# A change to a kernel

A Trainium2 kernel in Tile. Each change is traced through the code before it is run; then its result is given, and at the end why.

## The inputs

From the reference program:

~~~python
D_MODEL = 1024
BATCH = 1
SEQ = 512
DEPTH = 1
DEC_BATCH = 8
DEC_SEQ = 1
PAST_LEN = 256
PAGE_SIZE = 128
HEAD_DIM = 64
DN_HEADS = 8
NSA_HEADS = 8
NSA_KV_HEADS = 2
NSA_GROUP = NSA_HEADS // NSA_KV_HEADS
DN_WIDTH = DN_HEADS * HEAD_DIM
NSA_WIDTH = NSA_HEADS * HEAD_DIM
MIX_WIDTH = DN_WIDTH + NSA_WIDTH
CONV_WIDTH = 4
DN_CONV_DIM = 3 * DN_WIDTH
DN_CHUNK = 64
CMP_BLOCK = 64
SEL_BLOCK = 64
TOP_N = 16
N_LOCAL_BLOCKS = 2
WINDOW = 512
CMP_HIDDEN = 128
Q_BLOCK = 128
NSA_KV_KINDS = 6
MEM_LEN = 256
MEM_HEADS = 4
MEM_HEAD_DIM = D_MODEL // MEM_HEADS
D_FF = 4 * D_MODEL
RMS_EPS = 1e-6
FORCE_SCORE = 1e3
NEG_INF = -1e30
ATTN_SCALE = HEAD_DIM ** -0.5
OFF_DN_QKV = 0
OFF_DN_Z = OFF_DN_QKV + DN_CONV_DIM
OFF_DN_B = OFF_DN_Z + DN_WIDTH
OFF_DN_A = OFF_DN_B + DN_HEADS
OFF_NSA_Q = OFF_DN_A + DN_HEADS
OFF_NSA_KV = OFF_NSA_Q + NSA_WIDTH
OFF_NSA_G = OFF_NSA_KV + NSA_KV_KINDS * NSA_KV_HEADS * HEAD_DIM
IN_COLS = OFF_NSA_G + 3 * NSA_HEADS
~~~

The reference program's inputs, by name, type and shape:

~~~text
x_prompt: float32 [1, 512, 1024]
x_sample: float32 [8, 1, 1024]
mem_prompt: float32 [1, 256, 1024]
cache_nsa_kv: float32 [1, 20, 128, 4, 2, 64]
cache_win_kv: float32 [1, 8, 256, 2, 2, 64]
cache_mem_kv: float32 [1, 8, 256, 2, 4, 256]
state_dn_conv: float32 [1, 8, 3, 1536]
state_dn_rec: float32 [1, 8, 8, 64, 64]
page_table: int32 [8, 2]
ln_mix: float32 [1, 1024]
w_in: float32 [1, 1024, 3368]
dn_conv_w: float32 [1, 4, 1536]
dn_a_log: float32 [1, 8]
dn_dt_bias: float32 [1, 8]
dn_norm: float32 [1, 64]
cmp_pe: float32 [1, 2, 64, 64]
cmp_w1: float32 [1, 2, 4096, 128]
cmp_b1: float32 [1, 2, 128]
cmp_w2: float32 [1, 2, 128, 64]
w_out: float32 [1, 1024, 1024]
ln_mem: float32 [1, 1024]
ln_memkv: float32 [1, 1024]
w_mem_q: float32 [1, 1024, 1024]
w_mem_kv: float32 [1, 1024, 2048]
w_mem_o: float32 [1, 1024, 1024]
ln_ffn: float32 [1, 1024]
w_up: float32 [1, 1024, 4096]
w_down: float32 [1, 4096, 1024]
ln_final: float32 [1024]
~~~

## The kernel

This version passes the check below. Parts that the changes do not touch are left out, as marked.

~~~python
from contextlib import ExitStack
import numpy as np
import concourse.bass as bass
from concourse import mybir
F32 = mybir.dt.float32
F32R = mybir.dt.float32r
BF16 = mybir.dt.bfloat16
I32 = mybir.dt.int32
AF = mybir.ActivationFunctionType
ALU = mybir.AluOpType
AX = mybir.AxisListType
TILE = dict(schedule_with_timeline_sim=True)
# ... lines 13 to 21 left out
def constants():
    c = np.zeros((128, C_COLS), np.float32)
    p = np.arange(128)[:, None]
    f = np.arange(128)[None, :]
# ... lines 26 to 29 left out
    c[:, C_CAU:C_CAU + 128] = np.where(f <= p, 0.0, NEG)
    c[:, C_I64:C_I64 + 64] = p % 64 == f[:, :64]
    q = p + 128 * np.arange(4)[None, :]
    ok = (64 * (np.arange(8) + 1) - 1)[None, None, :] <= q[:, :, None]
    c[:, C_CMPM:C_CMPM + 32] = ok.reshape(128, 32)
    c[:, C_CMPA:C_CMPA + 32] = np.where(ok, 0.0, NEG).reshape(128, 32)
    c[:64, C_HB:C_HB + 8] = p[:64] // 8 == np.arange(8)[None, :]
    c[:64, C_XB:C_XB + 8] = np.where(p[:64] // 8 == np.arange(8)[None, :], 0.0, NEG)
    c[:64, C_XC:C_XC + 32] = np.where(p[:64] // 8 == np.arange(32)[None, :] // 4, 0.0, NEG)
    c[:, C_PP] = np.arange(128)
# ... lines 40 to 47 left out
def win_columns():
    q0, k0, v0, z0, kv0 = 0, 512, 1024, 1536, 2576
    tiles = []
    for nm, base in (("k", k0), ("q", q0), ("v", v0)):
        tiles += [(f"{nm}{j}", dims(base + 128 * j)) for j in range(4)]
    tiles += [("ck", dims(kv0)), ("cv", dims(kv0 + 128)), ("sk", dims(kv0 + 256)), ("wk", dims(kv0 + 512)), ("sv", dims(kv0 + 384)), ("wv", dims(kv0 + 640))]
    for r in range(4):
        tiles.append((f"nq{r}", dims(2064 + 64 * r, 64) + dims(2064 + 64 * (r + 4), 64)))
    tiles += [(f"z{j}", dims(z0 + 128 * j)) for j in range(4)]
    return tiles
# ... lines 58 to 64 left out
def layout(i):
    a = {k: np.asarray(v) for k, v in i.items()}
    def fm(x):
        return x.T.reshape(8, 128, -1).transpose(1, 0, 2)
    def panels(w):
        k, n = w.shape
        return w.reshape(k // 1024, 8, 128, n // 128, 128).transpose(0, 3, 2, 1, 4)
    o = {"consts": constants()}
    xp, xs = a["x_prompt"][0], a["x_sample"][:, 0]
    o["xa"] = fm(xp[:256])
    o["xb"] = fm(np.concatenate([xp[256:], xs], 0))
    o["xm"] = fm(a["mem_prompt"][0])
    w = a["w_in"][0]
    o["w_in"] = np.stack([panels(w[:, c])[0, 0] for _, c in win_columns()])
    o["w_bag"] = w[:, bag_columns()].reshape(8, 128, 40).transpose(1, 0, 2)
    wo = a["w_out"][0]
    rows = list(range(512))
    for h in nsa_heads():
        rows += dims(512 + 64 * h, 64)
    o["w_out"] = panels(wo[rows])[0]
    o["w_mq"] = panels(a["w_mem_q"][0])[0]
    o["w_mo"] = panels(a["w_mem_o"][0])[0]
    o["w_mk"] = panels(a["w_mem_kv"][0][:, :1024])[0]
    o["w_mv"] = a["w_mem_kv"][0][:, 1024:].reshape(4, 2, 128, 2, 512).transpose(3, 0, 2, 1, 4)
    o["w_up"] = panels(a["w_up"][0])[0]
    o["w_dn"] = panels(a["w_down"][0])
# ... lines 91 to 94 left out
    al = np.tile(a["dn_a_log"][0][None, :], (128, 4))
    dt = np.tile(a["dn_dt_bias"][0][None, :], (128, 4))
    o["small"] = np.concatenate(
        g + [a["cmp_b1"][0].T, np.concatenate([dnn, dnn])[:, None], cw, cs, al, dt], 1)
# ... lines 99 to 102 left out
    npg = pages.shape[0]
# ... lines 104 to 106 left out
    o["pages"] = np.concatenate([cmp_, skt, sv], 1)
    o["page_table"] = np.tile(a["page_table"].reshape(1, 16), (128, 1))
    win = a["cache_win_kv"][0]
    o["wkt"] = win[:, :, 0].transpose(2, 3, 0, 1).reshape(128, 8, 256)
    o["wv"] = win[:, :, 1].reshape(8, 2, 128, 128).transpose(2, 0, 1, 3)
# ... lines 112 to 116 left out
    return {k: np.ascontiguousarray(v) for k, v in o.items()}
# ... lines 118 to 122 left out
def unlayout(r):
    y = np.concatenate([r["ya"], r["yb"]], 2).transpose(2, 1, 0).reshape(520, 1024)
    kv = r["kvp"].reshape(6, 2, 64, 520).transpose(3, 0, 1, 2)
    win_s = np.concatenate([r["win_s"].reshape(8, 255, 2, 2, 64), kv[512:, 4:][:, None]], 1)[None]
# ... lines 127 to 131 left out
    out = (
        y[:512].reshape(1, 512, 1024), y[512:].reshape(8, 1, 1024),
        kv[:512, :4].reshape(1, 1, 512, 4, 2, 64), kv[:512, 4:].reshape(1, 1, 512, 2, 2, 64),
        np.concatenate([mk, mv], 1).reshape(1, 1, 256, 2, 4, 256),
        cv[:3].reshape(1, 1, 3, 1536), rp,
        kv[512:, :4].reshape(1, 8, 1, 4, 2, 64), win_s,
        np.concatenate([cs, cv[3:].reshape(8, 1, 1536)], 1).reshape(1, 8, 3, 1536),
        r["rec_s"].transpose(2, 1, 0, 3).reshape(1, 8, 8, 64, 64),
    )
    return tuple(np.ascontiguousarray(x) for x in out)
class Build:
    def __init__(self, tc, I, O, dbg=None):
        self.tc, self.nc, self.I, self.O, self.dbg = tc, tc.nc, I, O, dbg
# ... lines 145 to 148 left out
    def mm(self, out, lhsT, rhs, start=True, stop=True):
        self.nc.tensor.matmul(out, lhsT, rhs, start=start, stop=stop, skip_group_check=True)
    def copy(self, out, in_):
        self.flip ^= 1
        if self.flip:
            self.nc.scalar.copy(out, in_)
        else:
            self.nc.vector.tensor_copy(out, in_)
    def transpose(self, out, in_):
        k = in_.shape[0]
        self.nc.tensor.transpose(out, in_, self.ident[:k, :k])
    def psum(self, tag):
        t = self.ps.tile([128, 512], F32, tag=tag, name=f"ps_{tag}", bufs=1 if tag in "om" else 2)
        return t
    def split(self, hi, lo, x):
        self.nc.scalar.copy(hi, x)
        self.nc.vector.tensor_tensor(lo, x, hi.bitcast(F32), op=ALU.subtract)
    def panel(self, src):
# ... lines 167 to 174 stand in the diff
    def mm3(self, out, ahi, alo, bhi, blo, start, stop):
        self.mm(out, ahi, bhi, start=start, stop=False)
        self.mm(out, ahi, blo, start=False, stop=False)
        self.mm(out, alo, bhi, start=False, stop=stop)
    def gemm(self, w, x, n, k0=8):
        hi, lo = w
        ps = self.psum("g")
        m = hi.shape[2]
# ... lines 183 to 189 stand in the diff
        ws = [(j, self.panel(panels[j])) for j in js]
        for h in range(2):
            for j, w in ws:
                done(j, h, self.gemm(w, xs[h], HN[h]))
    def ssq(self, acc, c, x, n, eng=None):
        nc = self.nc
        eng = eng or nc.gpsimd
        if c == 0:
            nc.scalar.activation(acc[:, :n], x, AF.Square)
# ... lines 199 to 201 left out
        eng.tensor_tensor(acc[:, :n], acc[:, :n], sq[:, :n], op=ALU.add)
    def rstd(self, acc, n, tag="t"):
        nc = self.nc
        ps = self.psum(tag)
        self.mm(ps[:, :n], self.ones[:], acc[:, :n])
# ... lines 207 to 210 left out
    def normed(self, x, n, r, gain, hi, lo):
        nc = self.nc
        for c in range(8):
            y = self.tp.tile([128, 264], F32, tag="xn", name="xn", bufs=3)
# ... lines 215 to 217 left out
            self.split(hi[:, c, :], lo[:, c, :], y[:, :n])
# ... lines 219 to 222 left out
    def run(self):
        tc, nc, I = self.tc, self.nc, self.I
        with ExitStack() as es:
            pool = lambda **k: es.enter_context(tc.tile_pool(**k))
            self.cp = pool(name="cp", bufs=1)
            self.xp = pool(name="xp", bufs=1)
            self.xnp = pool(name="xnp", bufs=1)
            self.wp = pool(name="wp", bufs=3)
            self.tp = pool(name="tp", bufs=2)
            self.ps = pool(name="ps", bufs=2, space=bass.MemoryType.PSUM)
            self.dp = pool(name="dp", bufs=1, space=bass.MemoryType.DRAM)
            self.setup()
            self.mixers()
            self.rest()
    def setup(self):
        nc, I, cp = self.nc, self.I, self.cp
# ... lines 239 to 241 left out
        for c in range(0, 8, 2):
            nc.sync.dma_start(self.xh[0][:, c:c + 2, :], I["xa"][:, c:c + 2, :])
        small = self.small = cp.tile([128, S_COLS], F32, name="small")
        nc.sync.dma_start(small[:], I["small"])
        for c in range(0, 8, 4):
            nc.sync.dma_start(self.xh[1][:, c:c + 4, :], I["xb"][:, c:c + 4, :])
        cst = self.cst = cp.tile([128, C_COLS], F32, name="cst")
        nc.sync.dma_start(cst[:], I["consts"])
# ... lines 250 to 259 left out
        self.xn = []
        for h in range(2):
            n = HN[h]
            acc = self.tp.tile([128, 264], F32, tag="ssq", name="ssq")
            for c in range(8):
                self.ssq(acc, c, self.xh[h][:, c, :], n, nc.vector)
            r = self.rstd(acc, n)
            hl = self.xhl(h)
            self.normed(self.xh[h], n, r, 0, *hl)
            self.xn.append(hl)
    def mixers(self):
        tc, nc, I, O = self.tc, self.nc, self.I, self.O
        with ExitStack() as es:
# ... lines 273 to 276 left out
            tiles = win_columns()
            names = [n for n, _ in tiles]
            panels = [I["w_in"][j] for j in range(len(tiles))]
            self.alloc_dn()
            self.zs = self.mp.tile([128, 4, 8], F32, name="zs")
            self.nq = self.mp.tile([128, 4, 520], F32, name="nq")
            self.nk = {b: self.mp.tile([128, 520], F32, name=f"nk{b}") for b in ("s", "w")}
            self.nv = {b: self.mp.tile([128, 4, 128], F32, name=f"nv{b}") for b in ("s", "w")}
            self.vnew = {b: self.mp.tile([8, 128], F32, name=f"vn{b}") for b in ("s", "w")}
            def done(j, h, ps):
                n = names[j]
                if n == "bag":
                    self.bag(h, ps)
                elif n in ("ck", "cv"):
                    self.cmp_tile("ck cv".split().index(n), h, ps)
                elif n[0] in "kqv" and n[1].isdigit():
                    self.dn_tile(n[0], int(n[1]), h, ps)
                elif n[0] == "z":
                    self.z_tile(int(n[1]), h, ps)
                elif n[:2] == "nq":
                    r = int(n[2])
                    t0 = 256 * h
                    nc.scalar.activation(self.nq[:, r, t0:t0 + HN[h]], ps, AF.Copy, scale=0.125)
                else:
# ... lines 301 to 309 stand in the diff
            self.cmp_hidden(0)
            self.cmp_blocks(1)
            run("q0", "q1")
            run("q2", "q3")
            self.dn_mats()
            self.dn_solve()
            self.cmp_hidden(1)
            run("v0", "v1")
            run("v2", "v3")
            run("sk", "wk")
            run("sv", "wv")
            self.dn_samples()
            run("nq0", "nq1")
# ... lines 323 to 336 stand in the diff
        pg = mp.tile([128, 16], I32, name="pg")
        nc.sync.dma_start(pg[:], I["page_table"])
        self.idx = mp.tile([128, 16], I32, name="idx")
        nc.vector.tensor_scalar(self.idx[:], pg[:], 128.0, self.cst[:, C_PP:C_PP + 1], op0=ALU.mult, op1=ALU.add)
        self.w2 = mp.tile([128, 2, 64], F32, name="w2")
        nc.sync.dma_start(self.w2[:], I["w2"])
    def gather(self, out, k, off):
        self.nc.gpsimd.indirect_dma_start(
            out=out, out_offset=None, in_=self.I["pages"],
            in_offset=bass.IndirectOffsetOnAxis(ap=self.idx[:, k:k + 1], axis=0), element_offset=off)
    def cmp_tile(self, kind, h, ps):
        t0 = 256 * h
        if h == 0:
            self.kvt = getattr(self, "kvt", {})
            self.kvt[kind] = self.ap.tile([128, 520], F32, tag="kv", name="kv")
        self.copy(self.kvt[kind][:, t0:t0 + HN[h]], ps)
# ... lines 353 to 356 left out
    def cmp_blocks(self, kind):
        nc = self.nc
        kv = self.kvt[kind]
        G = self.G = self.xp.tile([128, 81, 32], F32, tag="x", name="G")
        src = kv[:, 0:512].rearrange("p (b k r) -> p b k r", b=8, r=2)
        for g in range(2):
            for par in range(2):
                self.copy(G[64 * par:64 * par + 64, 8 * g:8 * g + 8, :], src[64 * g:64 * g + 64, :, :, par])
        nc.gpsimd.dma_start(G[:, 16, :], self.I["pe"][kind])
        for k in range(16):
            self.gather(G[:, 17 + 4 * k:21 + 4 * k, :].rearrange("p a b -> p (a b)"), k, 128 * kind)
    def cmp_hidden(self, kind):
        nc, mp, ap, G = self.nc, self.mp, self.ap, self.G
        ps1 = self.psum("m")
        for q in range(4):
            w = self.wp.tile([128, 8, 128], F32, tag="raw", name="w1", bufs=2)
            nc.sync.dma_start(w[:], self.I["w1"][kind, q])
# ... lines 374 to 382 left out
        if kind == 0:
# ... lines 384 to 388 left out
            for g in range(2):
                p = slice(64 * g, 64 * g + 64)
# ... lines 391 to 405 left out
    def kv_tile(self, n, h, ps):
        nc, ap = self.nc, self.ap
        t0 = 256 * h
        br = n[0]
        kind = {"sk": 2, "sv": 3, "wk": 4, "wv": 5}[n]
        if n[1] == "k":
            dst = self.nk[br]
        else:
            if h == 0:
                self.kvt[kind] = ap.tile([128, 520], F32, tag="kv", name="kv")
            dst = self.kvt[kind]
        self.copy(dst[:, t0:t0 + HN[h]], ps)
# ... lines 418 to 420 left out
        if n[1] == "v":
# ... lines 422 to 424 left out
            self.copy(self.nv[br][:].rearrange("p c f -> p (c f)"), pt[:])
            pt = self.psum("t")
            self.transpose(pt[0:8, 0:128], dst[:, 512:520])
            self.copy(self.vnew[br][:], pt[0:8, 0:128])
# ... lines 429 to 434 left out
    def decay(self, out, x, dt, al, shape):
        nc = self.nc
        y = self.mp.tile(shape, F32, name=f"dy{shape[0]}")
        l = self.mp.tile(shape, F32, name=f"dl{shape[0]}")
# ... lines 439 to 441 left out
        nc.scalar.activation(l[:], l[:], AF.Ln, bias=self.eps[:shape[0], 1:2])
# ... lines 443 to 445 left out
    def bag(self, h, ps):
        nc, mp, sm = self.nc, self.mp, self.small
        if h == 0:
            self.bt = self.ap.tile([128, 520], F32, tag="pre", name="bt", bufs=3)[0:40]
        bt = self.bt
        self.copy(bt[:, 256 * h:256 * h + HN[h]], ps)
# ... lines 452 to 477 left out
        self.be = mp.tile([128, 2, 32], F32, name="be")
# ... lines 479 to 488 left out
    def alloc_dn(self):
        mp = self.mp
        self.qk = [mp.tile([128, 2, 2, 512], F32, tag=f"qk{i}", name=f"qk{i}") for i in range(2)]
        self.vt = mp.tile([128, 4, 512], F32, name="vt")
        self.kt = mp.tile([128, 4, 512], F32, name="kt")
        self.P = mp.tile([128, 4, 8, 128], F32, name="P")
# ... lines 495 to 500 left out
    def dn_tile(self, kind, j, h, ps):
        nc, ap, sm = self.nc, self.ap, self.small
        ct = {"q": 0, "k": 4, "v": 8}[kind] + j
        if h == 0:
            self.pre = getattr(self, "pre", {})
            pre = self.pre[ct] = ap.tile([128, 515], F32, tag="pre", name="pre", bufs=3)
            nc.gpsimd.memset(pre[:, 0:3], 0.0)
            nc.scalar.copy(pre[:, 3:259], ps)
            return
        pre = self.pre.pop(ct)
        nc.scalar.copy(pre[:, 259:515], ps[:, 0:256])
        nc.scalar.copy(self.cv[:, ct, 3:11], ps[:, 256:264])
        nc.gpsimd.tensor_copy(self.cv[:, ct, 0:3], pre[:, 512:515])
        acc = ap.tile([128, 512], F32, tag="acc", name="acc")
        w = lambda i: sm[:, S_CW + 4 * ct + i:S_CW + 4 * ct + i + 1]
        nc.scalar.activation(acc[:], pre[:, 0:512], AF.Copy, scale=w(0))
        for i in range(1, 4):
            nc.vector.scalar_tensor_tensor(acc[:], pre[:, i:i + 512], w(i), acc[:], op0=ALU.mult, op1=ALU.add)
        s = ap.tile([128, 512], F32, tag="sgm", name="sgm")
        nc.vector.tensor_scalar(s[:], acc[:], -43.0, None, op0=ALU.max)
        self.silu_gate(s[:], None)
        nc.gpsimd.tensor_tensor(acc[:], acc[:], s[:], op=ALU.mult)
        if kind == "v":
            src = acc[:]
        else:
            nc.scalar.activation(s[:], acc[:], AF.Square)
# ... lines 527 to 530 left out
            src = []
            for i in range(2):
                dst = self.qk[i][:, :, "qk".index(kind), 128 * j:128 * j + 128]
                src += [dst[:, 0], dst[:, 1]]
                c2 = lambda x: x[:, 256 * i:256 * i + 256].rearrange("p (c t) -> p c t", c=2)
                nc.vector.scalar_tensor_tensor(dst, c2(acc), 0.125 if kind == "q" else 1.0, c2(s), op0=ALU.mult, op1=ALU.mult)
# ... lines 537 to 539 left out
        for c in range(4):
            self.transpose(pt[:, 128 * c:128 * c + 128], src[c] if kind == "k" else src[:, 128 * c:128 * c + 128])
        pt = pt[:].rearrange("p (c f) -> p c f", c=4)
        if kind == "v":
            self.copy(self.vt[:, :, 128 * j:128 * j + 128], pt)
        else:
            sc = self.ex[:, 1, :, 2 * j:2 * j + 2].unsqueeze(3).to_broadcast([128, 4, 2, 64])
            nc.vector.tensor_tensor(self.kt[:, :, 128 * j:128 * j + 128].rearrange("p c (e d) -> p c e d", e=2),
                                    pt.rearrange("p c (e d) -> p c e d", e=2), sc, op=ALU.mult)
    def dn_decay(self):
        nc, ap, tri = self.nc, self.ap, self.cst[:, C_TRI:C_TRI + 128]
        t4 = tri.unsqueeze(1).to_broadcast([128, 4, 128])
        for c in range(4):
            for g in range(2):
                G = ap.tile([128, 4, 128], F32, tag="DT", name="GT")
# ... lines 555 to 557 left out
                dt = self.P[:, c, 4 * g:4 * g + 4, :]
                nc.scalar.activation(dt.rearrange("p h i -> p (h i)"), E[:], AF.Exp)
                nc.gpsimd.tensor_tensor(dt, dt, t4, op=ALU.mult)
    def dn_mats(self):
        nc, ap, P = self.nc, self.ap, self.P
        self.aqd = self.dp.tile([4, 128, 8, 128], F32, name="aqd")
        for c in range(4):
            AQ = ap.tile([128, 8, 128], F32, tag=("nb", "Xs")[c % 2], name="AQ", bufs=1)
            qT, kT = (self.qk[c // 2][:, c % 2, i, :] for i in range(2))
            for g in range(2):
                for e in range(2):
                    r = slice(64 * e, 64 * e + 64)
                    pk = self.psum("s")
                    for a in range(2):
                        t = slice(128 * (2 * g + a), 128 * (2 * g + a) + 128)
                        self.mm(pk[:, 128 * a:128 * a + 128], kT[r, t], kT[r, t])
                        self.mm(pk[:, 256 + 128 * a:384 + 128 * a], kT[r, t], qT[r, t])
                    hs = slice(4 * g + e, 4 * g + 4, 2)
                    nc.vector.tensor_tensor(AQ[:, hs, :], pk[:, 256:512].rearrange("p (a i) -> p a i", a=2), P[:, c, hs, :], op=ALU.mult)
                    for a in range(2):
                        h = 4 * g + 2 * a + e
                        nc.vector.scalar_tensor_tensor(P[:, c, h, :], pk[:, 128 * a:128 * a + 128], self.sg[:, c, h:h + 1],
                                                       P[:, c, h, :], op0=ALU.mult, op1=ALU.mult)
            nc.gpsimd.dma_start(self.aqd[c], AQ[:])
    def dn_solve(self):
        nc, ap = self.nc, self.ap
        P = self.P[:].rearrange("p c h i -> p (c h) i")
        nb = ap.tile([128, 32, 32], F32, tag="nb", name="nb", bufs=1)
        X = ap.tile([128, 32, 32], F32, tag="Xs", name="Xs", bufs=1)
        blk = [slice(32 * b, 32 * b + 32) for b in range(4)]
        for s in blk:
            nc.vector.transpose(nb[s], P[s, :, s].rearrange("p c i -> p i c"))
# ... lines 590 to 592 left out
        for j in range(31):
# ... lines 594 to 596 left out
            nc.gpsimd.tensor_tensor(tv, nb[:, j + 1:32, j].unsqueeze(2).to_broadcast([128, n, m]),
                                    X[:, j, 0:m].unsqueeze(1).to_broadcast([128, n, m]), op=ALU.mult)
            nc.gpsimd.tensor_tensor(X[:, j + 1:32, 0:m], X[:, j + 1:32, 0:m], tv, op=ALU.subtract)
        for s in blk:
            nc.vector.transpose(P[s, :, s].rearrange("p c i -> p i c"), X[s])
        self.X = X
    def dn_double(self):
        nc, ap, X = self.nc, self.ap, self.X
        P = self.P[:].rearrange("p c h i -> p (c h) i")
        blk = [slice(32 * b, 32 * b + 32) for b in range(4)]
        XB = ap.tile([128, 32, 32], F32, tag="nb", name="XB", bufs=1)
        for s in blk[:3]:
            nc.vector.transpose(XB[s].rearrange("p c j -> p j c"), X[s].rearrange("p i j -> p j i"))
        Y = ap.tile([64, 32, 32], F32, tag="Xs", name="Y", bufs=1)
        nc.scalar.copy(Y[0:32], XB[0:32])
        for k0 in (0, 16):
            for lo in (0, 64):
                pt, pu = self.psum("s"), self.psum("t")
                p, u = (t[:].rearrange("p (c i) -> p c i", c=16) for t in (pt, pu))
                ts = ap.tile([128, 16, 32], F32, tag="acc", name="ts")
                a, b = slice(lo, lo + 32), slice(lo + 32, lo + 64)
                for k in range(16):
                    self.mm(p[b, k, :], P[a, k0 + k, b], XB[a, k0 + k, :])
                self.copy(ts[b], p[b])
                for k in range(16):
                    self.mm(u[a, k, :], ts[b, k, :], P[b, k0 + k, b])
                    if lo == 0:
                        self.mm(u[b, k, :], P[b, k0 + k, b], ts[b, k, :])
                nc.vector.tensor_scalar(P[a, k0:k0 + 16, b], u[a], -1.0, None, op0=ALU.mult)
                if lo == 0:
                    nc.vector.tensor_scalar(Y[b, k0:k0 + 16, :], u[b], -1.0, None, op0=ALU.mult)
        for k1 in (0, 8, 16, 24):
            pt, pu = self.psum("s"), self.psum("t")
            p, u = (t[:].rearrange("p (c i) -> p c i", c=8) for t in (pt, pu))
            ts = ap.tile([128, 8, 64], F32, tag="acc", name="ts2")
            for k in range(8):
                self.mm(p[64:128, k, 0:32], P[0:64, k1 + k, 64:128], Y[0:64, k1 + k, :])
            for k in range(8):
                self.mm(p[64:128, k, 32:64], P[32:64, k1 + k, 64:128], XB[32:64, k1 + k, :])
            self.copy(ts[64:128], p[64:128])
            for k in range(8):
                self.mm(u[0:64, k, :], ts[64:128, k, :], P[64:128, k1 + k, 64:128])
            nc.vector.tensor_scalar(P[0:64, k1:k1 + 8, 64:128], u[0:64], -1.0, None, op0=ALU.mult)
    def head_norm(self, o, P, H, out):
        nc, ap = self.nc, self.ap
        q = ap.tile([128, 512], F32, tag="sgm", name="hq")
        qv = q[:P, 0:64 * H].rearrange("p (h d) -> p h d", h=H)
        m = ap.tile([128, 8], F32, tag="hm", name="hm", bufs=2)
        nc.gpsimd.tensor_tensor(qv, o, o, op=ALU.mult)
        nc.vector.tensor_reduce(m[:P, 0:H], qv, axis=AX.X, op=ALU.add)
        nc.scalar.activation(m[:P, 0:H], m[:P, 0:H], AF.Ln, bias=self.eps[:P, 0:1], scale=1.0 / 64)
        nc.scalar.activation(m[:P, 0:H], m[:P, 0:H], AF.Exp, scale=-0.5)
        nc.vector.tensor_tensor(out, o, m[:P, 0:H].unsqueeze(2).to_broadcast([P, H, 64]), op=ALU.mult)
    def dn_chain(self):
        nc, ap, mp = self.nc, self.ap, self.mp
# ... lines 652 to 656 left out
        def state(c):
            rr = self.vt[:, c, :]
            if c:
                qT, kT = (self.qk[c // 2][:, c % 2, i, :] for i in range(2))
                pk, pq = self.psum("s"), self.psum("t")
                for ps, x in ((pk, kT), (pq, qT)):
                    for p in range(4):
                        self.mm(ps[:, 128 * p:128 * p + 128], x[:, 128 * p:128 * p + 128], S[:, p, :])
                r = ap.tile([128, 512], F32, tag="pre", name="cr", bufs=3)
# ... lines 666 to 671 stand in the diff
                    nc.gpsimd.tensor_tensor(sv, sv, self.ex[r0, 2, c, e:8:2].unsqueeze(2).to_broadcast([64, 4, 64]), op=ALU.mult)
            pv = self.psum("s")
            for h in range(8):
# ... lines 675 to 680 stand in the diff
                self.mm(pu[p0:p0 + 64, 64 * (h // 2):64 * (h // 2) + 64], self.kt[:, c, 64 * h:64 * h + 64], v[:, 64 * h:64 * h + 64])
            for e in range(2):
                r0 = slice(64 * e, 64 * e + 64)
                sv = S[r0, :, 64 * e:64 * e + 64]
                uv = pu[r0, 0:256].rearrange("p (a d) -> p a d", a=4)
                if c:
                    nc.vector.tensor_tensor(sv, sv, uv, op=ALU.add)
                else:
                    nc.vector.tensor_copy(sv, uv)
            if c:
# ... lines 691 to 699 stand in the diff
            if c:
                nc.vector.tensor_tensor(o[:], po[:], qe[c][:], op=ALU.add)
            else:
                nc.scalar.copy(o[:], po[:])
            self.head_norm(h8(o[:]), 128, 8, h8(o[:]))
            pt = self.psum("t")
# ... lines 706 to 739 stand in the diff
        w = sm[:, S_CW:S_CW + 48].rearrange("p (c j) -> p c j", j=4)
        nc.sync.dma_start(self.O["cs_o"], st[:, :, 1:3, :])
        nc.gpsimd.dma_start(self.O["cv_o"], self.cv[:])
        a = mp.tile([128, 12, 8], F32, name="sa")
        t = mp.tile([128, 12, 8], F32, name="st_")
        eng = nc.gpsimd
# ... lines 746 to 771 left out
    def dn_state(self):
        nc, ap, mp = self.nc, self.ap, self.mp
        q, k, v, kb, dec = self.sample
        nc.sync.dma_start(self.vt[:], self.I["rec"].rearrange("p c b v -> p c (b v)"))
        po = mp.tile([128, 32], F32, name="so")
        i64 = self.cst[:, C_I64:C_I64 + 64].unsqueeze(1).to_broadcast([128, 8, 64])
        for c in range(4):
            R = self.vt[:, c, :].rearrange("p (b v) -> p b v", b=8)
            b8 = slice(8 * c, 8 * c + 8)
            bc = lambda x: x[:, b8].unsqueeze(2).to_broadcast([128, 8, 64])
            t1 = ap.tile([128, 8, 64], F32, tag="DT", name="st1")
            t2 = ap.tile([128, 8, 64], F32, tag="DT", name="st2")
            nc.gpsimd.tensor_tensor(t1[:], R, bc(kb), op=ALU.mult)
            nc.vector.tensor_tensor(t2[:], i64, bc(v), op=ALU.mult)
            nc.vector.tensor_tensor(t1[:], t1[:], t2[:], op=ALU.add)
# ... lines 787 to 789 left out
            nc.vector.tensor_tensor(t2[:], ps[:].rearrange("p (b v) -> p b v", b=8), bc(k), op=ALU.mult)
            nc.vector.tensor_tensor(R, R, t2[:], op=ALU.add)
            ps = self.psum("m")
            for b in range(8):
                for e in range(2):
                    r = slice(64 * e, 64 * e + 64)
                    self.mm(ps[r, b:b + 1], R[r, b, :], q[r, 8 * c + b:8 * c + b + 1])
            nc.vector.tensor_copy(po[:, b8], ps[:, 0:8])
        nc.gpsimd.dma_start(self.O["rec_s"].rearrange("p c b v -> p c (b v)"), self.vt[:])
        t = mp.tile([128, 32], F32, name="sot")
        nc.vector.tensor_tensor(t[:], po[:], po[:], op=ALU.mult)
        ps = self.psum("m")
# ... lines 802 to 804 left out
        nc.vector.tensor_tensor(po[:], po[:], t[:], op=ALU.mult)
        self.osm = mp.tile([128, 4, 8], F32, name="osm")
        nc.vector.scalar_tensor_tensor(self.osm[:].rearrange("p c b -> p (c b)"), po[:], self.small[:, S_DNN:S_DNN + 1],
                                       self.zs[:].rearrange("p c b -> p (c b)"), op0=ALU.mult, op1=ALU.mult)
    def nsa_cmp_prompt(self):
        nc, ap, mp = self.nc, self.ap, self.mp
        ps = self.psum("m")
        for qi in range(4):
            for r in range(4):
                self.mm(ps[:, 64 * qi + 16 * r:64 * qi + 16 * r + 16], self.nq[:, r, 128 * qi:128 * qi + 128], self.kcz[:])
# ... lines 815 to 822 left out
        nc.vector.tensor_tensor(sv, sv, mb, op=ALU.subtract)
# ... lines 824 to 827 left out
        nc.vector.reciprocal(mv, mv)
        nc.vector.tensor_tensor(m[:], m[:], self.sg[:, :, 16:40:3], op=ALU.mult)
        nc.vector.tensor_tensor(sv, sv, mb, op=ALU.mult)
        pt = self.psum("m")
        for qi in range(4):
# ... lines 833 to 839 stand in the diff
        kp = {}
        kpt = self.xp.tile([128, 2, 2, 2, 512], F32R, tag="x", name="kp")
        for x, br in enumerate("sw"):
            for g in range(2):
                t = kp[br, g] = kpt[:, x, g]
                src = self.nk[br][64 * g:64 * g + 64, 0:512]
                for rows in (lo_, up_):
                    nc.scalar.copy(t[rows, 0, :], src)
                for rows in (lo_, up_):
# ... lines 849 to 860 stand in the diff
                self.mm(po[64 * g:64 * g + 64, :], self.vcz[:, 2 * r + g, :], self.pc[:], True, False)
            for x, br in enumerate("sw"):
# ... lines 863 to 873 stand in the diff
                        self.mm(s[:, n - 128:n], self.idb[:], self.caub[:], False, True)
                        m = ap.tile([128, 2], F32, tag="am", name="am", bufs=4)
                        nc.vector.tensor_reduce(m[:, 0:1], s[:, 0:n], axis=AX.X, op=ALU.max, negate=True)
                        nc.scalar.activation(p[:, 0:n], s[:, 0:n], AF.Exp, bias=m[:, 0:1], accum_out=m[:, 1:2])
                        nc.vector.reciprocal(m[:, 1:2], m[:, 1:2])
                        gate = self.sg[:, qi, 16 + 3 * h + 1 + x:16 + 3 * h + 2 + x]
                        nc.vector.tensor_scalar(p[:, 0:n], p[:, 0:n], m[:, 1:2], gate, op0=ALU.mult, op1=ALU.mult)
                        pt = self.psum("t")
                        for j in range(qi + 1):
                            self.transpose(pt[:, 128 * j:128 * j + 128], p[:, 128 * j:128 * j + 128])
                        nc.scalar.copy(t[:, 0:n], pt[:, 0:n])
# ... lines 885 to 904 stand in the diff
                        self.gather(k[:, b // 2, b % 2, 128 * p:128 * p + 128], 2 * b + p, 256)
                for b in range(8):
                    for p in range(2):
                        self.gather(v[b // 4][:, b % 4, p, :], 2 * b + p, 384)
            return k, v
        nc.sync.dma_start(self.O["win_s"], self.I["win"][:, 1:256, :])
# ... lines 911 to 915 left out
        for g in range(2):
            rows = slice(64 * g, 64 * g + 64)
            src = self.nq[rows, :, 512:520].rearrange("p r b -> p b r")
            nc.vector.tensor_copy(qa[rows, :, g:8:2], src)
            for b in range(8):
                nc.vector.tensor_copy(qz[rows, b, 8 * b + g:8 * b + 8:2], self.nq[rows, :, 512 + b])
# ... lines 922 to 933 left out
        po = self.psum("m")
        s = self.psum("s")
        self.mm(s[0:64, 0:32], qaf, self.kcs[:])
        e = ap.tile([64, 32], F32, tag="nc", name="ncm", bufs=1)
        nc.vector.tensor_tensor(e[:], s[0:64, 0:32], self.cst[0:64, C_XC:C_XC + 32], op=ALU.add)
        softmax(e[:], 0)
        pt = self.psum("t")
# ... lines 941 to 947 stand in the diff
            s = self.psum("s")
            for b in range(8):
                self.mm(s[0:64, 0:256], qz[:, b, :], kt[:, b // 2, b % 2, :], b == 0, b == 7)
            self.mm(s[0:64, 256:264], qaf, self.nk[br][:, 512:520])
            e = ap.tile([64, 264], F32, tag="sgm", name="ns")
            nc.scalar.copy(e[:, 0:256], s[0:64, 0:256])
# ... lines 954 to 958 left out
            self.transpose(pt[0:8, 128:192], e[:, 256:264])
            nc.vector.tensor_copy(big[:].rearrange("p a c -> p (a c)"), pt[:, 0:128])
            nc.vector.tensor_copy(new[:], pt[0:8, 128:192])
            self.mm(po[:, 0:64], self.vnew[br][:], new[:], False, False)
            for b in range(8):
# ... lines 964 to 976 stand in the diff
        self.ssq(acc, c, xh[:, c, :], HN[h])
    def rest(self):
        tc, nc, I, O = self.tc, self.nc, self.I, self.O
        X = self.xp.tile([128, 8, 520], F32, tag="x", name="x2")
        self.xh = [X[:, :, 0:256], X[:, :, 256:520]]
        nc.sync.dma_start(self.xh[0], I["xa"])
        nc.sync.dma_start(self.xh[1], I["xb"])
        with ExitStack() as es:
# ... lines 985 to 987 left out
            accs = [self.tp.tile([128, 264], F32, tag="ssq", name="ssq") for _ in range(2)]
            self.gemm_pairs([I["w_out"][j] for j in range(8)], self.xs,
                            lambda j, h, ps: self.residual(self.xh[h], accs[h], j, h, ps))
            xs = self.next_norm(accs, 2)
# ... lines 992 to 995 left out
            self.gemm_pairs([I["w_mq"][j] for j in range(8)], xs, put)
            xs = [self.xhl(h) for h in range(2)]
            self.mem_samples(xs)
            accs = [self.tp.tile([128, 264], F32, tag="ssq", name="ssq") for _ in range(2)]
            self.gemm_pairs([I["w_mo"][j] for j in range(8)], xs,
                            lambda j, h, ps: self.residual(self.xh[h], accs[h], j, h, ps))
            xs = self.next_norm(accs, 3)
        with ExitStack() as es:
            pool = lambda **k: es.enter_context(tc.tile_pool(**k))
            self.ap = pool(name="ap3", bufs=2, reuse_waits="tile")
            for q in range(4):
                hs = [(self.ap.tile([128, 8, HN[h]], F32R, tag=f"hh{h}", name=f"hh{h}"),
                       self.ap.tile([128, 8, HN[h]], F32R, tag=f"hl{h}", name=f"hl{h}")) for h in range(2)]
                def up(j, h, ps):
# ... lines 1010 to 1014 left out
                    self.split(hs[h][0][:, j, :], hs[h][1][:, j, :], s[:, :n])
                self.gemm_pairs([I["w_up"][8 * q + j] for j in range(8)], xs, up)
                if q < 3:
                    dn = lambda j, h, ps: nc.vector.tensor_tensor(self.xh[h][:, j, :], self.xh[h][:, j, :], ps, op=ALU.add)
                else:
                    accs = [self.tp.tile([128, 264], F32, tag="ssq", name="ssq") for _ in range(2)]
                    dn = lambda j, h, ps: self.residual(self.xh[h], accs[h], j, h, ps)
                self.gemm_pairs([I["w_dn"][q, j] for j in range(8)], hs, dn)
            for h in range(2):
                n = HN[h]
                r = self.rstd(accs[h], n)
                for c in range(8):
                    y = self.tp.tile([128, 264], F32, tag="xn", name="y", bufs=3)
# ... lines 1028 to 1030 left out
    def next_norm(self, accs, gain):
        out = []
        for h in range(2):
# ... lines 1034 to 1036 left out
            out.append(hl)
        return out
    def mem_kv(self):
        nc, ap, mp, I = self.nc, self.ap, self.mp, self.I
        xm = [self.wp.tile([128, 4, 256], F32, tag="raw", name="xm", bufs=2) for i in range(2)]
        acc = self.tp.tile([128, 264], F32, tag="ssq", name="ssqm")
        for i in range(2):
            nc.sync.dma_start(xm[i][:], I["xm"][:, 4 * i:4 * i + 4])
        for c in range(8):
            self.ssq(acc, c, xm[c // 4][:, c % 4, :], 256)
        r = self.rstd(acc, 256, "g")
        hi, lo = (mp.tile([128, 8, 256], F32R, tag=f"qk{i}", name=f"xm{i}") for i in range(2))
        self.normed(xm, 256, r, 1, hi, lo)
        self.mkd = self.dp.tile([128, 8, 256], F32, name="mkd")
        self.mvd = self.dp.tile([256, 1024], F32, name="mvd")
        for j in range(8):
            ps = self.gemm(self.panel(I["w_mk"][j]), (hi, lo), 256)
            t = ap.tile([128, 256], F32, tag="kv", name="mkt")
            self.copy(t[:], ps)
            nc.gpsimd.dma_start(self.mkd[:, j, :], t[:])
        for p in range(2):
            pv = [self.psum("g"), self.psum("g")]
            for k4 in range(4):
                whi, wlo = self.panel(I["w_mv"][p, k4])
                for m in range(2):
                    ms = slice(128 * m, 128 * m + 128)
                    for k in range(2):
                        kk = 2 * k4 + k
                        self.mm3(pv[m][:], hi[:, kk, ms], lo[:, kk, ms], whi[:, k, :], wlo[:, k, :], kk == 0, kk == 7)
            for m in range(2):
                fs = slice(512 * p, 512 * p + 512)
                t = ap.tile([128, 512], F32, tag="kv", name="mvt")
                self.copy(t[:], pv[m][:])
# ... lines 1070 to 1072 left out
    def mem_load(self):
        self.mK = []
        for b in range(8):
            t = self.ap.tile([128, 8, 256], F32, tag="mK", name="mK", bufs=4)
            self.nc.sync.dma_start(t[:], self.I["mkt"][b])
            self.mK.append(t)
    def mem_head(self, xs, h):
# ... lines 1080 to 1086 left out
        self.split(k[0][:], k[1][:], kr[:])
        self.split(v[0][:], v[1][:], vr[:])
        for h2 in range(2):
            q = [ap.tile([128, 2, 256], F32R, tag=f"mq{i}", name=f"mq{i}") for i in range(2)]
            self.split(q[0][:], q[1][:], self.qm[:, 2 * h:2 * h + 2, 256 * h2:256 * h2 + 256])
            pT = [ap.tile([128, 2, 256], F32R, tag=f"mp{i}", name=f"mp{i}") for i in range(2)]
            pt = self.psum("t")
            for i in range(2):
                qs = slice(128 * i, 128 * i + 128)
# ... lines 1096 to 1098 left out
                m = ap.tile([128, 2], F32, tag="mm", name="mmx", bufs=4)
# ... lines 1100 to 1106 left out
            self.split(pT[0][:].rearrange("p a b -> p (a b)"), pT[1][:].rearrange("p a b -> p (a b)"), pt[:])
            for d in range(2):
                fs = slice(128 * d, 128 * d + 128)
                po = self.psum("om"[d])
                for mt in range(2):
                    self.mm3(po[:, 0:256], v[0][:, mt, fs], v[1][:, mt, fs], pT[0][:, mt, :], pT[1][:, mt, :], mt == 0, mt == 1)
                self.split(xs[h2][0][:, 2 * h + d, 0:256], xs[h2][1][:, 2 * h + d, 0:256], po[:, 0:256])
    def mem_samples(self, xs):
        nc, ap, mp = self.nc, self.ap, self.mp
# ... lines 1116 to 1122 left out
        self.mem_head(xs, 0)
# ... lines 1124 to 1129 left out
        for b in range(8):
            t = ap.tile([128, 2, 1024], F32, tag="mK", name="mV", bufs=4)
            nc.sync.dma_start(t[:], self.I["mv"][b])
            V.append(t)
# ... lines 1134 to 1146 left out
        for b4 in range(2):
            self.mem_head(xs, 1 + b4)
            po = [self.psum("g"), self.psum("g")]
            for b in range(4):
                for mt in range(2):
                    for f in range(2):
                        self.mm(po[f][32 * b:32 * b + 32, :], pz[:, mt, 4 * b4 + b, :], V[4 * b4 + b][:, mt, 512 * f:512 * f + 512], mt == 0, mt == 1)
            for f in range(2):
                self.copy(os_[b4][:, 512 * f:512 * f + 512], po[f][:])
        self.mem_head(xs, 3)
        for h in range(4):
# ... lines 1158 to 1163 left out
            self.split(xs[1][0][:, 2 * h:2 * h + 2, 256:264], xs[1][1][:, 2 * h:2 * h + 2, 256:264], v)
def kernel(**inputs):
    import concourse.bacc as bacc
    import concourse.tile as tile
    from concourse.bass_utils import run_bass_kernel_spmd
    arrays = layout(inputs)
    nc = bacc.Bacc("TRN2", target_bir_lowering=False, num_devices=1)
    I = {n: nc.dram_tensor(f"in_{n}", a.shape, mybir.dt.from_np(a.dtype), kind="ExternalInput").ap() for n, a in arrays.items()}
    O = {n: nc.dram_tensor(f"out_{n}", s, F32, kind="ExternalOutput").ap() for n, s in OUTS.items()}
    with tile.TileContext(nc, **TILE) as tc:
        Build(tc, I, O).run()
    r = run_bass_kernel_spmd(nc, [{f"in_{n}": a for n, a in arrays.items()}], core_ids=[0])
    return unlayout({n: r.results[0][f"out_{n}"] for n in OUTS})
~~~

## The check

Each version is built for the chip and then run in the instruction-level simulator with its race detector on. The run must end, and the outputs must be finite and agree with the reference within bounds. A version can fail by a data race, a semaphore race, a deadlock, NaN or inf, wrong values, a read of memory that it has not written, or a refusal by the build. The simulator fills memory that was never written with NaN and refuses most reads of bytes that still belong to an earlier tile. Tile gives a tile its slot at its first write; tiles of one tag take their slots in the order in which the code first writes them, while other ready work may be reordered; a deadlock over slots is found when the kernel is built.

## Change 1, to the kernel above

~~~diff
--- before.py
+++ after.py
@@ -167,8 +167,8 @@
         n = src.shape[-1]
         shape = [128, 8, n] if n <= 128 else [128, 2, n]
         raw = self.wp.tile(shape, F32, tag="raw", name="wraw", bufs=2)
-        hi = self.wp.tile(shape, F32R, tag="whi", name="whi")
-        lo = self.wp.tile(shape, F32R, tag="wlo", name="wlo")
+        hi = self.wp.tile(shape, F32R, tag="whi", name="whi", bufs=2)
+        lo = self.wp.tile(shape, F32R, tag="wlo", name="wlo", bufs=2)
         self.nc.sync.dma_start(raw[:], src)
         self.split(hi[:], lo[:], raw[:])
         return hi, lo
@@ -183,7 +183,7 @@
         for k in range(8):
             self.mm3(ps[:m, :n], hi[:, k, :], lo[:, k, :], x[0][:, k, :], x[1][:, k, :], k == 0, k == 7)
         return ps[:m, :n]
-    def gemm_pairs(self, panels, xs, done, group=2):
+    def gemm_pairs(self, panels, xs, done, group=1):
         for i in range(0, len(panels), group):
             self.gemm_group(panels, range(i, min(i + group, len(panels))), xs, done)
     def gemm_group(self, panels, js, xs, done):
@@ -301,9 +301,10 @@
                     self.kv_tile(n, h, ps)
             names.append("bag")
             panels.append(I["w_bag"])
-            def run(*tiles):
-                self.gemm_group(panels, [names.index(t) for t in tiles], self.xn, done)
-            run("bag", "k0", "k1")
+            def run(*tiles, group=1):
+                self.gemm_pairs([panels[names.index(t)] for t in tiles], self.xn, lambda j, h, ps: done(names.index(tiles[j]), h, ps), group)
+            run("bag", "k0", group=2)
+            run("k1")
             self.dn_decay()
             run("ck", "cv")
             run("k2", "k3")
@@ -323,14 +324,22 @@
             run("nq2", "nq3")
             self.dn_double()
             self.nsa_cmp_prompt()
-            self.dn_chain()
-            run("z0", "z1")
-            run("z2", "z3")
+            chain, nsa = self.dn_chain(), self.nsa_prompt()
+            for i, _ in enumerate(chain):
+                if i < 9:
+                    next(nsa)
+                if i in (4, 8):
+                    run(*(("z0", "z1") if i == 4 else ("z2", "z3")))
+            self.dn_gate()
             self.dn_state()
+            samples = self.nsa_samples()
+            for i, _ in enumerate(nsa):
+                if i % 8 == 7:
+                    next(samples, None)
+            for _ in samples:
+                pass
             self.xs = [self.xhl(h) for h in range(2)]
-            samples = self.nsa_samples()
-            self.nsa_prompt(lambda r: r and next(samples))
-            self.dn_out()
+            self.mixed()
             self.mem_kv()
     def load_pages(self):
         nc, I, mp = self.nc, self.I, self.mp
@@ -666,6 +675,7 @@
                 nc.vector.tensor_tensor(h8(r[:]), h8(pk[:]), bc(self.ex[:, 0, c, :]), op=ALU.mult)
                 nc.vector.tensor_tensor(r[:], rr, r[:], op=ALU.subtract)
                 rr = r[:]
+                yield
                 for e in range(2):
                     r0 = slice(64 * e, 64 * e + 64)
                     sv = S[r0, :, 64 * e:64 * e + 64]
@@ -675,6 +685,7 @@
                 self.mm(pv[:, 64 * h:64 * h + 64], self.P[:, c, h, :], rr[:, 64 * h:64 * h + 64])
             v = vn[c] = ap.tile([128, 512], F32, tag="acc", name="cvn")
             nc.vector.tensor_tensor(h8(v[:]), h8(pv[:]), bc(self.sg[:, c, 0:8]), op=ALU.mult)
+            yield
             pu = self.psum("m")
             for h in range(8):
                 p0 = 64 * (h % 2)
@@ -691,9 +702,9 @@
                 q = qe[c] = ap.tile([128, 512], F32, tag="pre", name="cq", bufs=3)
                 nc.vector.tensor_tensor(h8(q[:]), h8(pq[:]), bc(self.ex[:, 0, c, :]), op=ALU.mult)
         def output(c):
-            AQ = ap.tile([128, 8, 128], F32, tag=("nb", "Xs")[c % 2], name="cAQ", bufs=1)
+            AQ = ap.tile([128, 8, 128], F32, tag="nb", name="cAQ", bufs=1)
             nc.sync.dma_start(AQ[:], self.aqd[c])
-            po = self.psum("o")
+            po = self.psum("m")
             for h in range(8):
                 self.mm(po[:, 64 * h:64 * h + 64], AQ[:, h, :], vn[c][:, 64 * h:64 * h + 64])
             o = ap.tile([128, 512], F32, tag="sgm", name="co")
@@ -706,34 +717,41 @@
             for p in range(4):
                 self.transpose(pt[:, 128 * p:128 * p + 128], o[:, 128 * p:128 * p + 128])
             nc.scalar.activation(self.kt[:, c, :], pt[:], AF.Copy, scale=self.small[:, S_DNN:S_DNN + 1])
-        state(0)
+        yield from state(0)
         for c in range(1, 4):
-            state(c)
+            yield from state(c)
             output(c - 1)
+            yield
         output(3)
         for e in range(2):
             r0 = slice(64 * e, 64 * e + 64)
             nc.gpsimd.dma_start(self.O["rec_p"][r0], S[r0, :, 64 * e:64 * e + 64])
-    def dn_out(self):
-        for c in range(4):
-            hi, lo = self.xs[c // 2]
-            t = slice(128 * (c % 2), 128 * (c % 2) + 128)
-            if c == 3:
+    def mixed(self):
+        for h in range(2):
+            hi, lo = self.xs[h]
+            for j in range(4):
+                self.split(hi[:, 4 + j, 0:256], lo[:, 4 + j, 0:256], self.nq[:, j, 256 * h:256 * h + 256])
+            for c in (2 * h, 2 * h + 1):
+                t = slice(128 * (c % 2), 128 * (c % 2) + 128)
+                self.split(hi[:, 0:4, t], lo[:, 0:4, t], self.kt[:, c, :].rearrange("p (a t) -> p a t", a=4))
+            if h:
                 self.split(hi[:, 0:4, 256:264], lo[:, 0:4, 256:264], self.osm[:])
-            self.split(hi[:, 0:4, t], lo[:, 0:4, t], self.kt[:, c, :].rearrange("p (a t) -> p a t", a=4))
+                self.split(hi[:, 4:8, 256:264], lo[:, 4:8, 256:264], self.nqs[:])
     def z_tile(self, j, h, ps):
         nc = self.nc
         n = HN[h]
         if h == 0:
-            self.zt = self.ap.tile([128, 520], F32, tag=("kv", "DT")[j // 2], name="zt")
-        s = self.zt[:, 256 * h:256 * h + n]
+            self.pre["z", j] = self.ap.tile([128, 520], F32, tag=("kv", "DT")[j // 2], name="zt")
+        s = self.pre["z", j][:, 256 * h:256 * h + n]
         nc.vector.tensor_scalar(s, ps, -43.0, None, op0=ALU.max)
         self.silu_gate(s, None)
         nc.vector.tensor_tensor(s, ps, s, op=ALU.mult)
-        o = self.kt[:, 2 * h:2 * h + 2, 128 * j:128 * j + 128]
-        nc.gpsimd.tensor_tensor(o, o, s[:, 0:256].rearrange("p (c t) -> p c t", c=2), op=ALU.mult)
         if h:
             nc.vector.tensor_copy(self.zs[:, j, :], s[:, 256:264])
+    def dn_gate(self):
+        for j in range(4):
+            o = self.kt[:, :, 128 * j:128 * j + 128]
+            self.nc.gpsimd.tensor_tensor(o, o, self.pre.pop(("z", j))[:, 0:512].rearrange("p (c t) -> p c t", c=4), op=ALU.mult)
     def dn_samples(self):
         nc, ap, mp, sm = self.nc, self.ap, self.mp, self.small
         st = sm[:, S_CS:S_CS + 288].rearrange("p (c j b) -> p c j b", j=3, b=8)
@@ -833,7 +851,7 @@
             self.transpose(pt[0:64, 128 * qi:128 * qi + 128], s[:, qi].rearrange("p h n -> p (h n)"))
         self.pc = mp.tile([64, 512], F32, name="pc")
         self.copy(self.pc[:], pt[0:64, :])
-    def nsa_prompt(self, then):
+    def nsa_prompt(self):
         nc, ap, mp = self.nc, self.ap, self.mp
         lo_ = slice(0, 64)
         up_ = slice(64, 128)
@@ -849,12 +867,13 @@
                     nc.vector.tensor_tensor(t[rows, 1, :], src, t[64 * g:64 * g + 64, 0, :].bitcast(F32), op=ALU.subtract)
         for r in range(4):
             qp = []
+            qpt = ap.tile([128, 2, 512], F32R, tag=("Xs", "nb")[r % 2], name="qp", bufs=1)
             for g in range(2):
-                t = ap.tile([128, 512], F32R, tag=("pre", "acc")[g], name=f"qp{g}", bufs=3 - g)
+                t = qpt[:, g]
                 rows, oth = (lo_, up_) if g == 0 else (up_, lo_)
                 src = self.nq[rows, r, 0:512]
-                nc.scalar.copy(t[rows], src)
-                nc.vector.tensor_tensor(t[oth], src, t[rows].bitcast(F32), op=ALU.subtract)
+                nc.scalar.copy(t[rows, :], src)
+                nc.vector.tensor_tensor(t[oth, :], src, t[rows, :].bitcast(F32), op=ALU.subtract)
                 qp.append(t)
             po = self.psum("o")
             for g in range(2):
@@ -863,11 +882,12 @@
                 for qi in range(4):
                     q = slice(128 * qi, 128 * qi + 128)
                     n = 128 * (qi + 1)
-                    i = (qi + x) % 2
-                    p2, t2 = (self.P[:, 2 * i + k].rearrange("p (g a) t -> p g (a t)", g=2) for k in range(2))
+                    ts = []
                     for g in range(2):
                         h = 2 * r + g
-                        p, t = p2[:, g, :], t2[:, g, :]
+                        p = ap.tile([128, 512], F32, tag="np", name="np")
+                        t = ap.tile([128, 512], F32, tag="nt", name="nt")
+                        ts.append(t)
                         s = self.psum("s")
                         self.mm(s[:, 0:n], qp[g][:, q], kp[br, g][:, 0, 0:n], True, False)
                         self.mm(s[:, 0:n], qp[g][:, q], kp[br, g][:, 1, 0:n], False, False)
@@ -885,20 +905,19 @@
                     for j in range(qi + 1):
                         for g in range(2):
                             rows = slice(64 * g, 64 * g + 64)
-                            self.mm(po[rows, q], self.nv[br][:, j, rows], t2[:, g, 128 * j:128 * j + 128], False, x == 1 and j == qi)
-            for h in range(2):
-                hi, lo = self.xs[h]
-                self.split(hi[:, 4 + r, 0:256], lo[:, 4 + r, 0:256], po[:, 256 * h:256 * h + 256])
-            then(r)
+                            self.mm(po[rows, q], self.nv[br][:, j, rows], ts[g][:, 128 * j:128 * j + 128], False, x == 1 and j == qi)
+                    yield
+            nc.scalar.copy(self.nq[:, r, 0:512], po[:])
+            yield
     def nsa_samples(self):
         nc, ap, mp = self.nc, self.ap, self.mp
-        def load(br):
+        def load(x, br):
             k = self.vt[:].rearrange("p c (b t) -> p c b t", b=2)
-            v = [ap.tile([128, 4, 2, 128], F32, tag=("nb", "Xs")[i], name=f"vv{br}", bufs=1) for i in range(2)]
+            v = [self.P[:, 2 * x + i].rearrange("p (a b) t -> p a b t", b=2) for i in range(2)]
             if br == "w":
                 nc.gpsimd.dma_start(k, self.I["wkt"].rearrange("p (c b) t -> p c b t", b=2))
                 for i in range(2):
-                    nc.gpsimd.dma_start(v[i][:], self.I["wv"][:, 4 * i:4 * i + 4])
+                    nc.gpsimd.dma_start(v[i], self.I["wv"][:, 4 * i:4 * i + 4])
             else:
                 for b in range(8):
                     for p in range(2):
@@ -941,7 +960,7 @@
         self.transpose(pt[0:32, 0:64], e[:])
         nc.vector.tensor_copy(cm[:], pt[0:32, 0:64])
         self.mm(po[:, 0:64], self.vcs[:], cm[:], True, False)
-        loaded = load("s")
+        loaded = load(0, "s")
         yield
         for x, br in enumerate("sw"):
             kt, vv = loaded
@@ -964,13 +983,12 @@
                 for p in range(2):
                     self.mm(po[:, 8 * b:8 * b + 8], vv[b // 4][:, b % 4, p, :], big[:, p, 8 * b:8 * b + 8], False, x + p == 2)
             if x == 0:
-                loaded = load("w")
+                loaded = load(1, "w")
                 yield
-        pv = po[:, 0:64].rearrange("p (b r g) -> p r g b", b=8, r=4)
-        hi, lo = self.xs[1]
+        self.nqs = mp.tile([128, 4, 8], F32, name="nqs")
         for g in range(2):
             rows = slice(64 * g, 64 * g + 64)
-            self.split(hi[rows, 4:8, 256:264], lo[rows, 4:8, 256:264], pv[rows, :, g, :])
+            nc.vector.tensor_copy(self.nqs[rows], po[rows, 0:64].rearrange("p (b r g) -> p r g b", b=8, r=4)[:, :, g, :])
         yield
     def residual(self, xh, acc, c, h, ps):
         self.nc.vector.tensor_tensor(xh[:, c, :], xh[:, c, :], ps, op=ALU.add)
~~~

### Trace

1. The hunks in order.
   - `panel`: tags `whi` and `wlo` go from 3 slots to 2.
   - `gemm_pairs`: default group 2 becomes 1.
   - `run`: goes through `gemm_pairs` with a lambda that remaps `j`; `bag` and `k0` form one group, `k1` stands alone.
   - `mixers`: `dn_chain`, `nsa_prompt` and `nsa_samples` are interleaved; `dn_gate` and `mixed` are new.
   - `dn_chain`: three kinds of yield; `cAQ` always in tag `nb`; `po` from bank tag `m` instead of `o`.
   - `mixed` replaces `dn_out`. `z_tile` keeps tiles in `self.pre["z", j]`, with gating moved out.
   - `nsa_prompt`: `qpt` in `Xs`/`nb`, `np` and `nt` tiles instead of `self.P`, result copied into `self.nq`.
   - `nsa_samples`: values in `self.P`, result in `self.nqs`.

2. Do two weight slots suffice? `gemm_group` builds all panels of its group before the first gemm. The largest group is `run("bag", "k0", group=2)`, two `hi` and two `lo`. Every other caller takes one. `mem_kv` holds one panel at a time. `raw` keeps 2 slots, and each `raw` is released by its split. No cycle forms.

3. Does the remapped index name the right tile? For `run("z2","z3")` the list is `[panels[z2], panels[z3]]` and `j` runs 0, 1. `done(names.index(tiles[j]), h, ps)` turns that back into the global index. `names.append("bag")` and `panels.append` precede the first call. `tiles` in the lambda is `run`'s parameter, consumed before `run` returns.

4. Order inside groups. With bag and k0 together: bag h0, k0 h0, bag h1, k0 h1. `dn_tile("k", 0, 1)` reads `self.ex`, made by the bag path; bag h1 still comes before it, as in the old group. For the one-panel groups, order is j0 h0, j0 h1, j1 h0. `self.pre[ct]` and `self.kvt[kind]` are keyed by tile, so nothing depends on the old order. `residual` calls `ssq(acc, c, ...)` with c=0 first for each h, and h0 and h1 have separate `accs`. Closed.

5. Count the chain yields. `state(0)` skips the yield inside `if c:` and gives one (i=0). `state(1)` gives i=1, 2; `output(0)` is followed by i=3. Then `state(2)` gives 4, 5; `output(1)` 6; `state(3)` 7, 8; `output(2)` 9; then `output(3)` and the `rec_p` DMAs run and the generator ends. `enumerate` exhausts it.

6. Count the nsa yields. Each r gives 2 × 4 = 8 plus one after the copy to `nq`, so 9; all four give 36. `if i < 9: next(nsa)` takes exactly the nine of r=0. r=1 starts only in the later loop, after `output(3)`.

7. Tag `nb`, one slot. Writers in order from `dn_double` on: `XB` (last read in `dn_double`), `cAQ` for c=0..3, then `qpt` of r=1 and r=3. Could `cAQ` meet a live `qpt`? r=0 uses `("Xs", "nb")[0]`, which is `Xs`, and by step 6 the r=1 tile follows `cAQ(3)`. Tag `Xs` from `dn_double` on: `Y`, then `qpt` r=0 and r=2; `Y` is last read in `dn_double`. Size: 2·512·4 = 4096 bytes against 32·32·4 = 4096. Both samples value tiles that used these tags have moved away.

8. PSUM: `g`, `s`, `t` two each, `o` and `m` one each, 8 banks. nsa `po` holds `o` across nine yields; `output` now asks for `m`, so no other user of `o` stands between. In the chain, `pu` takes `m` after the second yield and is read by the `sv` updates before `output` takes `m`. No yield falls between `pu` and its reads.

9. Tag `t` across yields: `pq` is written before the first yield of `state(c)` and read after the second by the `cq` product. Two nsa steps in between need four `pt` tiles. Does this starve? `pq` holds one slot, and each nsa `pt` is released by `nc.scalar.copy(t[:, 0:n], pt[:, 0:n])`, so the other slot serves them one by one. Should a tile need `pq`'s own slot, the release is the `cq` product, which needs `pq`, `self.ex` and a `pre` slot. Live `pre` tiles are then `cq(c-1)`, `cr(c)`, `cq(c)`: three, for 3 slots. Its operands do not come from nsa. `pk` in `s` is consumed before the yield. No cycle.

10. `acc` with two slots: `vn[c-1]` and `vn[c]`. `qp` no longer takes `acc` or `pre`, so the interleaved steps add nothing there.

11. z tiles. i=4 puts z0 and z1 in `kv`, i=8 z2 and z3 in `DT`; they live until `dn_gate`. The printed chain and nsa lines take neither tag. `dn_state` takes `DT` after `dn_gate` pops all four. The pool's default slot count is left out. h0 writes columns 0..255 and h1 256..519; the gate reads 0:512 with c=4, so chunk c=2h+k reads column 256h+128k, as the old half-wise product did. `kt[:, c, :]` is written by `output(c)` for all four before the gate. `zs` is written at h=1 before `dn_state`.

12. `self.P` as storage. The old nsa scratch in P would have destroyed the P that `state(c)` still reads; `np` and `nt` avoid this. `self.P[:, 2 * x + i]` is [128, 8, 128], viewed as [128, 4, 2, 128], indices 0..3. It is read as `vv[b // 4][:, b % 4, p, :]`, and all eight b and both p are written by gather or DMA. The first load is at nsa i=7, after the chain and `dn_state`. `self.vt` then carries k; the `rec_s` DMA that reads it is an earlier tracked access.

13. Sample trips: 27 nsa yields remain, i=0..26, with `next(samples)` at 7, 15, 23. The generator has three yields, and the closing `for` drains it. Its `po` occupies `m` from 7 to 23; nsa asks only for `o`, `s`, `t`. `vt` is reloaded by `load(1, "w")` after the x=0 score matmuls in trace order.

14. The result in `nq`: `nc.scalar.copy(self.nq[:, r, 0:512], po[:])` comes after the `qp` copies of that r read the same columns. Samples read only 512:520. Is the whole accumulation in `po` finished? The last matmul of x=1, qi=3 precedes the copy. The PSUM to SBUF copy on ScalarE is legal by the Trainium skill's PSUM page, "PSUM — Partial Sum Buffer", which lets that engine read any dtype.

15. `nqs`: both row halves are written, g=0 and g=1, shapes [64,4,8] on both sides. `mixed` writes for h=0 columns 0:256 of rows 0..7 of `xs[0]`; for h=1 also 256:264 of 0:4 and 4:8. Every byte of `xs` is covered before `w_out` reads it. `xs` is first written in `mixed`, after the z runs that still read `xn`, as needed.

16. `qpt[:, g]` is [128,512]; `t[rows, :]` and `qp[g][:, q]` fit it. Space: −2·4096 for the weights, +4·2048 for `np` and `nt`, +128 for `nqs`: net 128 bytes. The total cannot be formed from the printed lines. `np`/`nt` slots: `ts` holds two `nt` tiles, and the pair is read before the next step.

17. Nothing found fails. The riskiest access is `pq` held in tag `t` over two interleaved nsa steps, closed by the nsa scalar copy that frees the other slot. Next is the values load into `self.P`, closed by its start after `output(3)`. Remaining doubt lies in 128 bytes of space and in unprinted tags. The forecast is a pass.

Verdict before the run: it passes the check (chance of passing: 84 in 100).

### Result

The version passed the check.

## Why change 1 passed

A near version deadlocked:

~~~text
DeadlockException: Deadlock detected!
Tile x2_5442 (needed by I-5443, InstDMACopy from kernel.py::1000) is waiting for a slot of tag 'x' of pool 'xp' (bufs=1); all of that tag's slots are held by kp_2841.
Tile qp_4224 (needed by I-4225, InstTensorCopy from kernel.py::875) is waiting for a slot of tag 'Xs' of pool 'ap' (bufs=1); all of that tag's slots are held by qp_2858.
Tile cAQ_3325 (needed by I-3326, InstDMACopy from kernel.py::706) is waiting for a slot of tag 'nb' of pool 'ap' (bufs=1); all of that tag's slots are held by cAQ_3018.
[cut]
~~~

From that version to this one:

~~~diff
--- before.py
+++ after.py
@@ -705,5 +705,5 @@
             AQ = ap.tile([128, 8, 128], F32, tag="nb", name="cAQ", bufs=1)
             nc.sync.dma_start(AQ[:], self.aqd[c])
-            po = self.psum("o")
+            po = self.psum("m")
             for h in range(8):
                 self.mm(po[:, 64 * h:64 * h + 64], AQ[:, h, :], vn[c][:, 64 * h:64 * h + 64])
~~~

The easiest break is the one-slot PSUM tag `o`. `nsa_prompt` takes `po = self.psum("o")` at its first `next(nsa)`. It accumulates over eight yields and frees the slot only at `nc.scalar.copy(self.nq[:, r, 0:512], po[:])`, in the ninth step. `output(0)` and `output(1)` are written inside that span. The line that keeps it right is `po = self.psum("m")`: in the printed lines that run during the chain, tag `m` is otherwise taken only by `pu`, whose reads end before `output` starts with no yield between. `dn_state` and the samples' `po` take it only after the chain.

The near version differs only in asking for `"o"` there. `output(0)` then waits for the nsa accumulator. The remaining nsa steps need `t` tiles that the code writes after `output(0)`'s own `pt`, which depends on its `po`. That closes a cycle. The message names only the queues behind it: `cAQ_3325` waits on `cAQ_3018`, likely the tile of `output(0)`, whose matmuls never get a `po`. `qp_4224` (likely r=2) waits on `qp_2858` (likely r=0), and `x2_5442` on `kp_2841`, both held by the unfinished nsa work. The message is cut and shows no entry for tag `o`, so that link comes from the code. The rule is the stated one: tiles of one tag are first written in code order.

The trace in hindsight. The forecast was right. Step 8 decided it: the nsa `po` "holds `o`" across the interleaved steps while `output` "now asks for `m`". It did not spell out the cycle that `"o"` would make, and step 17 ranked the `pq` hold in tag `t` first. That hold is also sound.

The counts recompute: chain yields i=0 to 9, nsa yields 36 with 27 left, sample trips at 7, 15 and 23, and 8 banks. Two counts in the trace are off, without effect on the verdict. Step 8 says that `po` holds `o` across nine yields, but the copy that frees it comes before the ninth, so it is held across eight. Step 9 says that four `pt` tiles fall inside the `pq` hold; that is so for c=1 and c=2, but for c=3 the second nsa step is only the copy to `nq`, so two fall inside. The space sum in step 16 (net 128 bytes) assumes two default slots for `np` and `nt`, which is not printed. Steps 10 and 11 lean on the same default, and step 4 on the unprinted bag lines. The pass settles the space and slot doubts for the build; chip behaviour was not run.

To carry over. When two generators are interleaved, list each tile held across a yield and check that the other generator takes no tile of that one-slot tag inside the span, then follow the shared tags for a cycle back to the release.
